# Hybrid decoder layer: windowed attention, gated recurrence, memory cross-attention, gated feed-forward

A Trainium2 kernel in Tile, and a series of changes to it. Each change is traced through the code, then its result is given.

The kernel carries 544 token columns (512 prompt, 32 sample) through one layer, with weights and activations split into a high and a low part for the projection matmuls. Projections are Python generators queued in `line`; `draw` and `need` advance them between pieces of attention work, and `parts_ahead` supplies their weight parts in the order of `wants`. Cross-attention results go through `put_ox` into `ox[half][head]`, and `add_mo` multiplies them by `w_mo`, adds them to `X` and collects sums of squares in `S3`. The feed-forward uses a seven-product block scheme whose operands `B11` to `T4` come from `ffn_parts`, `t_parts` and `gu_rest` for the gate and up projections. Slots and semaphores are derived from tile accesses in program order: a tile takes a slot at its first write and gives it up after its last accessor.

## The inputs

The reference program's inputs, by name, type and shape:

~~~text
x_prompt: float32 [1, 512, 2048]
x_sample: float32 [8, 4, 2048]
state_hgrn: float32 [1, 8, 8, 128, 128]
cache_swa_k: float32 [1, 8, 128, 2, 64]
cache_swa_v: float32 [1, 8, 128, 2, 64]
cache_mem_k: float32 [1, 8, 256, 4, 128]
cache_mem_v: float32 [1, 8, 256, 4, 128]
mem_prompt: float32 [1, 256, 2048]
norm_mix_w: float32 [1, 2048]
w_in: float32 [1, 2048, 5376]
hgrn_lb_logits: float32 [2, 1024]
hgrn_onorm_w: float32 [1, 128]
swa_sinks: float32 [1, 16]
rel_bias: float32 [32, 16]
w_out: float32 [1, 2048, 2048]
norm_xattn_w: float32 [1, 2048]
mem_norm_w: float32 [1, 2048]
w_mq: float32 [1, 2048, 512]
w_mk: float32 [1, 2048, 512]
w_mv: float32 [1, 2048, 512]
w_mo: float32 [1, 512, 2048]
norm_ffn_w: float32 [1, 2048]
w_gate: float32 [1, 2048, 5632]
w_up: float32 [1, 2048, 5632]
w_down: float32 [1, 5632, 2048]
norm_final_w: float32 [2048]
~~~

## The kernel

This version passes the check below. Parts that the changes do not touch are left out, as marked.

~~~python
import math
from collections import deque
from contextlib import ExitStack
from itertools import chain, count, cycle
import concourse.bass as bass
import concourse.tile as tile
from concourse import mybir
from concourse._compat import with_exitstack
F32 = mybir.dt.float32
F32R = mybir.dt.float32r
U8 = mybir.dt.uint8
AF = mybir.ActivationFunctionType
ALU = mybir.AluOpType
AX = mybir.AxisListType
PSUM = bass.MemoryType.PSUM
DRAM = bass.MemoryType.DRAM
P = 128
D = 2048
KD = D // P
TP = 512
DB, DS = 8, 4
TS = DB * DS
TT = TP + TS
H = 8
NH = 16
KV = 2
FF = 5632
NM = 256
MH = 4
MW = MH * P
EPS = 1e-6
NEG = -1.0e30
FFB = (8, 8, 7, 7, 7, 7)
WCH = 8
HALF = ((0, TT // 2), (TT // 2, TT))
XH = ((0, 256), (256, TT))
KORD = tuple(range(8, 16)) + tuple(range(8))
SPLIT = ALU.subtract
@with_exitstack
def hybrid_step(ctx: ExitStack, tc: tile.TileContext, a):
# ... lines 41 to 43 left out
    def pool(name, bufs=1, **kw):
        return ctx.enter_context(tc.tile_pool(name=name, bufs=bufs, **kw))
# ... lines 46 to 49 left out
    xnp = xn_ctx.enter_context(tc.tile_pool(name="xnp", bufs=1, side="right"))
# ... lines 51 to 53 left out
    def ps(name, tag="t"):
        return ps_s.tile([P, 512], F32, tag=tag, name=name, bufs=2 if tag == "s" else 1)
    def acc_tile(name):
        return ps_acc.tile([P, 2, 512], F32, tag="acc", name=name)
    ident = cst.tile([P, P], F32, name="ident")
    dma(ident, a["c_ident"])
    ones = cst.tile([P, P], F32, name="ones")
    nc.gpsimd.memset(ones, 1.0)
    def load_rsqrt():
        tc.keep_in_program_order(
            nc.scalar.preload_act_table_set("natural_log_exp_and_others")
        )
    def rsqrt(out, v, t, preload=True):
        if preload:
            load_rsqrt()
        nc.scalar.activation(out, v, AF.Ln)
        nc.scalar.activation(out, out, AF.Exp, scale=-0.5)
        nc.vector.tensor_mul(t, out, out)
        nc.vector.scalar_tensor_tensor(t, t, -0.5, v, ALU.mult, ALU.mult)
        nc.vector.scalar_tensor_tensor(out, t, 1.5, out, ALU.add, ALU.mult)
    VEC, VT = {}, {}
    def load_vecs(rows_in, name, parts, eng):
        n = sum(x.shape[0] for _, x in parts)
        row = rows_in.tile([n, P], F32, name=name + "_row")
# ... lines 78 to 84 left out
        VT[name] = cst.tile([P, n], F32, name=name)
        nc.vector.tensor_copy(VT[name], pt[:, :n])
    def rows(x):
        return x.rearrange("o (k p) -> (o k) p", p=P)
    def vcol(nm, k):
        t, c = VEC[nm]
        return VT[t][:, c + k : c + k + 1]
    def vcols(nm, k, n):
        t, c = VEC[nm]
        return VT[t][:, c + k : c + k + n]
    def load_part(w, k0, n, n0, width=P):
        m = n * width
        raw = wst.tile([P, WCH * P], F32, tag="raw", name="wraw", bufs=3)
# ... lines 98 to 102 left out
        hi = wst.tile([P, WCH * P], F32R, tag="hi", name="whi")
        lo = wst.tile([P, WCH * P], F32R, tag="lo", name="wlo")
# ... lines 105 to 109 left out
    def stream(w, kr0, chunks, n0, width=P):
        for c0, n in chunks:
            for j, part in enumerate(load_part(w, kr0 + c0, n, n0, width)):
                yield c0 + j, *part
    CK = ((8, 8), (0, 8))
# ... lines 115 to 127 left out
    def halves(t):
        return t.rearrange("p (a c) -> p a c", a=2)
    def xgroups():
        out = []
        for g in range(4):
            xh = xnp.tile([P, 4, TT], F32R, tag=f"xh{g}", name=f"xh{g}")
            xl = xnp.tile([P, 4, TT], F32R, tag=f"xl{g}", name=f"xl{g}")
            out += [(xh[:, j], xl[:, j], xh, xl) for j in range(4)]
        return out
    R = big.tile([P, TT], F32, tag="R", name="R1")
    w_in = a["w_in"][0]
    C_Q, C_F, C_I, C_G = 0, 1024, 2048, 3072
    C_SQ, C_SK, C_SV = 4096, 5120, 5248
    xT_d = dpool.tile([P, KD, TT], F32, name="xT_d")
    xn1 = xgroups()
    xp = a["x_prompt"][0].rearrange("(t p) d -> p t d", p=P)
    NX = 4
    DC = D // NX
    masks = cst.tile([P, 8, P // 2], U8, name="masks")
    with tc.tile_pool(name="ini", bufs=1) as ini:
        load_vecs(ini, "vec0", [("mix", rows(a["norm_mix_w"]))], dma)
        relx = ini.tile([33, NH], F32, name="relx")
        nc.gpsimd.memset(relx[32:33], 1.0)
        dma2(relx[:32], a["rel_bias"])
        oh = ini.tile([33, 3 * P], F32, name="oh")
        dma2(oh, a["c_oh"])
        ssp = ini.tile([P, 5, NX], F32, name="ssp")
        nc.gpsimd.memset(ssp, 0.0)
        xas = {}
        xsa = ini.tile([TS, D], F32, name="xsa")
        dma(xsa, a["x_sample"].rearrange("b t d -> (b t) d"))
        for c in (2, 3, 0, 1):
            xas[c] = ini.tile([P, 4, DC], F32, name=f"xa{c}")
# ... lines 161 to 167 left out
        xss = ini.tile([P, KD, TS], F32, name="xss")
        nc.scalar.copy(xss, pt)
        dma2(xT_d[:, :, TP:], xss)
        xsw = ini.tile([P, KD, TS], F32, name="xsw")
# ... lines 172 to 181 left out
        for n, k in enumerate(KORD):
# ... lines 183 to 193 left out
            xsp = ini.tile([P, TP], F32, tag="xsp", name="xsp", bufs=9)
# ... lines 195 to 199 left out
        def first_norm():
            for c in (2, 3, 0, 1):
                for t in range(5):
                    n = P if t < 4 else TS
                    sq = ini.tile([P, DC], F32, tag="sq", name="sq", bufs=2)
# ... lines 205 to 212 left out
            v1 = ini.tile([P, 5], F32, name="v1")
            nc.vector.tensor_reduce(v1, ssp, AX.X, ALU.add)
            nc.vector.tensor_scalar(v1, v1, 1.0 / D, EPS, ALU.mult, ALU.add)
            r1 = ini.tile([P, 5], F32, name="r1")
            rsqrt(r1, v1, ini.tile([P, 5], F32, name="r1t"))
            pt = ps("r_ps")
            pt2 = ps("r2_ps")
            for t in range(5):
                n = P if t < 4 else TS
                dg = ini.tile([P, P], F32, tag="dg", name="dg", bufs=2)
# ... lines 223 to 234 left out
        es_ = ini.tile([NH, 3 * P], F32, name="e_sb")
        nc.scalar.copy(es_, pe[:NH, : 3 * P])
        e_d = dpool.tile([NH, 3 * P], F32, name="e_d")
# ... lines 238 to 240 left out
        with tc.issue_after(spill.ins):
            mf = ini.tile([P, 8, P // 2], F32, name="mf")
# ... lines 243 to 257 left out
    M = [big.tile([P, 4, TT], F32, tag=f"res{g}", name=f"mix{g}") for g in range(4)]
    def mixt(k):
        return M[k // 4][:, k % 4, :]
    def in_tile(n0, parts=None):
        acc = acc_tile("in_ps")
        gemm(acc, w_in, 0, CK, n0, xn1, HALF, parts)
        return acc[:, :, : TT // 2]
    line = deque()
    wants = deque()
    made = set()
    def parts_ahead(late=None):
        before = []
        for i in count():
            if i == late:
                yield from before
                before = []
            if not wants:
                break
            w, n0, k0, n, width = wants.popleft()
            now = [(k0 + j, *p) for j, p in enumerate(load_part(w, k0, n, n0, width))]
            yield from before
            before = now
        yield from before
    wparts = parts_ahead()
    def add_in(name, n0, done):
        wants.extend((w_in, n0, k0, n, P) for k0, n in CK)
        def run():
            acc = acc_tile("in_ps")
            for j in range(KD):
                k, hi, lo = next(wparts)
                xh, xl = xn1[k][:2]
                for wt, xt, at in ((hi, xh, 0), (hi, xl, 1), (lo, xh, 2)):
                    for i, (b, e) in enumerate(HALF):
                        nc.tensor.matmul(
                            acc[:, i, : e - b], wt, xt[:, b:e],
                            start=j + at == 0, stop=j == KD - 1 and at == 2,
                        )
                    yield
            done(acc[:, :, : TT // 2])
            made.add(name)
        line.append(run())
    def draw(n):
        while n > 0 and line:
            try:
                next(line[0])
                n -= 1
            except StopIteration:
                line.popleft()
    def need(name):
        while name not in made:
            draw(1)
    HD = 64
    NB = TP // P
    def softmax(s, w, keys, n, pool_, tag):
        nm = pool_.tile([P, n], F32, tag=tag + "nm", name=tag + "nm", bufs=3)
        den = pool_.tile([P, n], F32, tag=tag + "den", name=tag + "den", bufs=3)
# ... lines 314 to 325 left out
    hg = hg_ctx.enter_context(tc.tile_pool(name="hg", bufs=1))
    hgs = hg_ctx.enter_context(tc.tile_pool(name="hgs", bufs=1))
    sc_ctx = ExitStack()
    sc = sc_ctx.enter_context(tc.tile_pool(name="swc", bufs=1))
    swp_ctx = ExitStack()
    sw = swp_ctx.enter_context(tc.tile_pool(name="swp", bufs=1))
    flip = sw.tile([P, P], F32, name="flip")
    dma2(flip, a["c_flip"])
    sinks = sw.tile([P, NH], F32, name="sinks")
    dma2(sinks, a["swa_sinks"].to_broadcast([P, NH]))
    kA = hg.tile([P, TT], F32, tag="q", name="kA")
    nc.vector.tensor_tensor(halves(kA), in_tile(C_SK, chain([first_part], first_w)), halves(R), ALU.mult)
    ksm = sc.tile([P, TS], F32, name="ksm")
    nc.scalar.copy(ksm, kA[:, TP:TT])
    vT = hg.tile([P, TT], F32, tag="vT", name="svT", bufs=2)
    nc.vector.tensor_tensor(halves(vT), in_tile(C_SV), halves(R), ALU.mult)
    krow, vrow = (hg.tile([P, NB, P], F32, tag=t, name=n) for t, n in (("kn", "krow"), ("vn", "vrow")))
# ... lines 343 to 347 left out
    kz = sw.tile([P, KV, 2, TP], F32, name="kz")
    nc.gpsimd.memset(kz, 0.0)
    vpad = sw.tile([P, NB, 5 * HD], F32, name="vpad")
# ... lines 351 to 370 left out
    knew = sc.tile([TS, P], F32, name="knew")
    nc.scalar.copy(knew, pn[:TS, P : 2 * P])
    vnew = sc.tile([P, 2, P], F32, name="vnew")
# ... lines 374 to 378 left out
    def swa_tile(i):
        bias_of[i] = sw.tile([P, 2, 2 * P], F32, tag="bias", name="bias", bufs=2)
        src = e_d[:]
        dma2(
            bias_of[i],
            bass.AP(
                tensor=src.tensor, offset=src.offset + 2 * i * 3 * P,
                ap=[[1, P], [3 * P, 2], [1, 2 * P]],
            ),
        )
    def swa_q(i):
        def done(acc):
            nc.vector.scalar_tensor_tensor(
                halves(mixt(i)), acc, HD**-0.5, halves(R), ALU.mult, ALU.mult
            )
        add_in(("sq", i), C_SQ + i * P, done)
    def swa_scores(i, qb):
# ... lines 396 to 402 left out
        s = sw.tile([P, 2, 2 * P + 1], F32, tag="s", name="s", bufs=3)
# ... lines 404 to 408 left out
    def swa_turn(i, qb):
# ... lines 410 to 420 left out
        pT = sw.tile([P, 4, P], F32, tag="pT", name="pT", bufs=2)
# ... lines 422 to 440 left out
    eh = hg.tile([P, H, H], F32, name="eh")
    dma2(eh, a["c_eh"])
    m32 = hg.tile([TS, DB], F32, name="m32")
    dma2(m32, a["c_m32"])
    mq = hg.tile([P, DB, TS], F32, name="mq")
    dma2(mq, a["c_mq"])
    lbm = hg.tile([P, H], F32, name="lbm")
    lb = hg.tile([P, H], F32, name="lb")
    hml = hg.tile([P, H], F32, name="hml")
# ... lines 450 to 460 left out
    onh = hg.tile([P, 1], F32, name="onh")
    nc.vector.tensor_scalar(onh, vcol("on", 0), 0.5, None, ALU.mult)
    ss8 = hg.tile([H, TT], F32, name="ss8")
    nc.vector.memset(ss8, 0.0)
    As = hgs.tile([P, TS], F32, name="As")
    sn = hgs.tile([P, 2, P], F32, name="sn")
    vm = hgs.tile([P, DB, P], F32, name="vm")
    for t in (As, sn, vm):
        nc.gpsimd.memset(t, 0.0)
    sel4 = hgs.tile([P, TS], F32, name="sel4")
    dma2(sel4, a["c_sel4"])
    heads_in = {}
    def add_head(h):
        hc = slice(h, h + 1)
        def done_f(acc):
            f = hg.tile([P, TT], F32, tag="f", name="f", bufs=2)
            nc.vector.tensor_tensor(halves(f), acc, halves(R), ALU.mult)
            nc.scalar.activation(f, f, AF.Tanh, scale=0.5)
            nc.vector.tensor_scalar(f, f, hml[:, hc], lb[:, hc], ALU.mult, ALU.add)
            heads_in["f"] = f
        def done_q(acc):
            heads_in["q"] = q = hg.tile([P, TT], F32, tag="q", name="q")
            nc.vector.tensor_tensor(halves(q), acc, halves(R), ALU.mult)
        def done_v(acc):
            heads_in["v"] = vT = hg.tile([P, TT], F32, tag="vT", name="vT", bufs=2)
            nc.vector.tensor_tensor(halves(vT), acc, halves(R), ALU.mult)
        def done_g(acc):
            g = hg.tile([P, TT], F32, tag="g", name="g")
            nc.vector.tensor_tensor(halves(g), acc, halves(R), ALU.mult)
            sg = hg.tile([P, TT], F32, tag="f", name="sg", bufs=2)
            nc.scalar.activation(sg, g, AF.Tanh, scale=0.5)
            nc.vector.scalar_tensor_tensor(sg, sg, 1.0, g, ALU.add, ALU.mult)
            heads_in["g"] = sg
# ... lines 494 to 501 left out
    def others():
        yield from swa_sample()
        mkp = mem_ctx.enter_context(tc.tile_pool(name="mkp", bufs=1, side="right"))
        keep["kmT"] = mkp.tile([P, MH, NM], F32, name="kmT")
        keep["vm"] = mkp.tile([P, NMT, MW], F32, name="vm_")
        yield from memory_kv(keep["kmT"], keep["vm"])
    pieces = others()
    at = [None]
    def step(acc=None):
        if at[0] is None or acc is not None:
            try:
                at[0] = pieces.send(acc)
            except StopIteration:
                at[0] = ()
    MKV_AT = {("v", 3): "w_mk", ("q", 4): "w_mv", ("v", 5): "w_mk", ("q", 6): "w_mv"}
# ... lines 517 to 519 left out
        def run():
            while at[0] is None:
                step()
            mh, ml = at[0]
            acc = acc_tile("mkv_ps")
            for j in range(KD):
                k, hi, lo = next(wparts)
                for wt, xt_, n in ((hi, mh, 0), (hi, ml, 1), (lo, mh, 2)):
                    nc.tensor.matmul(
                        acc[:, 0], xt_[:, k], wt,
                        start=j + n == 0, stop=j == KD - 1 and n == 2,
                    )
                    yield
            step(acc)
        line.append(run())
    units = [(i, qb) for i in range(8) for qb in range(NB)]
    AHEAD = 2
# ... lines 537 to 557 left out
    sqs = sc.tile([P, 8, TS], F32, name="sqs")
# ... lines 559 to 561 left out
    def swa_sample():
        sws_ctx = ExitStack()
        sw = sws_ctx.enter_context(tc.tile_pool(name="sws", bufs=1))
        relx2 = sw.tile([34, 2, NH], F32, name="relx2")
# ... lines 566 to 568 left out
        ohs = sw.tile([34, DS, P + 4 * TS], F32, tag="t4", name="ohs")
# ... lines 570 to 578 left out
        bs = sw.tile([P, 4, P + TS + 1], F32, name="bias_s")
# ... lines 580 to 583 left out
        kc = sw.tile([P, DB, P], F32, name="kc")
        dma2(kc, a["cache_swa_k"][0].rearrange("b t v d -> t b (v d)"))
        vx = sw.tile([P, DB, P + HD], F32, name="vx")
# ... lines 587 to 593 left out
        kcx = sw.tile([P, DB, P + TS], F32, tag="t5", name="kcx")
# ... lines 595 to 604 left out
        sqw = sw.tile([P, 8, TS], F32, name="sqw")
        dma2(sqw[:HD], sqs[HD:])
        dma2(sqw[HD:], sqs[:HD])
        qbd = sw.tile([P, DB, DS, 2, NH], F32, tag="t4", name="qbd")
# ... lines 609 to 619 left out
        sinkr = sw.tile([P, 1], F32, name="sinkr")
# ... lines 621 to 649 left out
        pT = sw.tile([P, 2, 4, DS, 2, NH], F32, tag="t5", name="spT")
# ... lines 651 to 653 left out
        pn_ = sw.tile([P, 4 * P], F32, name="spn")
# ... lines 655 to 683 left out
    NMT = NM // P
    def memory_kv(kmT, vm_):
        mw_ctx = ExitStack()
        mw = mw_ctx.enter_context(tc.tile_pool(name="mkw", bufs=1))
        for t in range(NMT):
            ts_ = slice(t * P, (t + 1) * P)
            mh = mw.tile([P, KD, P], F32R, tag="mh", name="mh")
            ml = mw.tile([P, KD, P], F32R, tag="ml", name="ml")
            sm = mw.tile([P, KD // 4], F32, tag="sm", name="sm")
            for c in range(KD // 4):
                cs = slice(4 * c, 4 * c + 4)
                mx_ = mw.tile([P, 4 * P], F32, tag="mx", name="mx", bufs=1)
# ... lines 696 to 702 left out
                mt = mw.tile([P, 4, P], F32, tag="mt", name="mt", bufs=1)
# ... lines 704 to 709 left out
                sq = mw.tile([P, 4 * P], F32, tag="mt", name="sq", bufs=1)
                nc.scalar.activation(sq, mx_, AF.Square, accum_out=sm[:, c : c + 1])
            vv = mw.tile([P, 1], F32, tag="vv", name="vv")
            nc.vector.tensor_reduce(vv, sm, AX.X, ALU.add)
            nc.vector.tensor_scalar(vv, vv, 1.0 / D, EPS, ALU.mult, ALU.add)
            rm = mw.tile([P, 1], F32, tag="rm", name="rm")
            rsqrt(rm, vv, mw.tile([P, 1], F32, tag="rmt", name="rmt"))
            for nm in ("p_mem_k", "p_mem_v"):
# ... lines 718 to 720 left out
                else:
                    dst = mw.tile([P, MW], F32, tag="mt", name="km")
# ... lines 723 to 732 left out
    def odd(x, hb):
        return x.rearrange("p (c k h) -> p c k h", k=2, h=hb)[:, :, 1] if hb else x
    def pairs(x, hb):
        return x.rearrange("p (c h) -> p c h", h=hb) if hb else x
    def hgrn_head(h):
        s0 = hgs.tile([P, DB, P], F32, tag="s0", name="s0")
# ... lines 739 to 742 left out
        kp = hg.tile([P, TT], F32, tag="kp", name="kp")
        nc.vector.tensor_scalar(kp, f, -1.0, 1.0, ALU.mult, ALU.add)
        qp = hg.tile([P, TT], F32, tag="qp", name="qp")
# ... lines 746 to 748 left out
        A = hg.tile([P, NB, P], F32, tag="A", name="A")
        pss = ps("hs_ps", "o")
        tot = f
        for lv in range(8):
# ... lines 753 to 793 left out
            nt = hg.tile([P, TT // 2], F32, tag="tot", name="tot", bufs=2)
            nc.vector.tensor_tensor(nt[:, :n], tv[:, :, 0], tv[:, :, 1], ALU.mult)
            if lv == 2:
                tots = hgs.tile([P, DB], F32, tag="tots", name="tots")
# ... lines 798 to 800 left out
        qm = hgs.tile([P, DB, TS], F32, tag="qm", name="qm")
# ... lines 802 to 806 left out
        vn = hg.tile([P, NB, P], F32, tag="vn", name="vn")
        kn = hg.tile([P, NB, P], F32, tag="kn", name="kn")
# ... lines 809 to 826 left out
        S = hg.tile([P, NB, P], F32, tag="S", name="S")
# ... lines 828 to 854 left out
        os_ = hgs.tile([P, P], F32, tag="os", name="os")
# ... lines 856 to 859 left out
        sq = hg.tile([P, TT], F32, tag="kp", name="osq")
# ... lines 861 to 891 left out
    hn = hg_ctx.enter_context(tc.tile_pool(name="hn", bufs=1))
    sel = hn.tile([P, H, P], F32, name="sel")
    dma2(sel, a["c_sel"])
    r8s = [hn.tile([P, TT], F32, name=f"r8{i}") for i in range(2)]
    for t in r8s:
        nc.gpsimd.memset(t, 0.0)
    def head_norms(r8):
        v8 = hn.tile([H, TT], F32, tag="v8", name="v8")
        nc.vector.tensor_scalar(v8, ss8, 1.0 / P, EPS, ALU.mult, ALU.add)
        rsqrt(r8[:H], v8, hn.tile([H, TT], F32, tag="v8t", name="v8t"))
# ... lines 902 to 905 left out
    for g in (2, 3, 0, 1):
# ... lines 907 to 916 left out
        for j in range(0, 4, 2):
# ... lines 918 to 920 left out
            nc.vector.tensor_tensor(
                xl[:, j : j + 2], x, xh[:, j : j + 2].bitcast(F32), SPLIT
            )
    X = [big.tile([P, 4, TT], F32, tag=f"res{g}", name=f"x{g}") for g in range(4)]
    def xt(k):
        return X[k // 4][:, k % 4, :]
    def sumsq(sq_sum, x, first, cols=slice(0, TT)):
        if first:
            nc.scalar.activation(sq_sum[:, cols], x, AF.Square)
            return
        t = small.tile([P, TT], F32, tag="sqt", name="sqt", bufs=2)
        n = cols.stop - cols.start
        nc.scalar.activation(t[:, :n], x, AF.Square)
        nc.vector.tensor_add(sq_sum[:, cols], sq_sum[:, cols], t[:, :n])
    def split_w(x, k, nm, pair, cols=slice(0, TT)):
        xh, xl = pair[:2]
        nc.scalar.activation(xh[:, cols], x, AF.Copy, scale=vcol(nm, k))
        nc.vector.scalar_tensor_tensor(
            xl[:, cols], x, vcol(nm, k), xh[:, cols].bitcast(F32), ALU.mult, SPLIT
        )
    def norm_rows(out, sums):
        for (b, e), s in zip(HALF, sums):
            pt = ps("nr_ps")[:, : TT // 2]
            n = s.shape[1]
            for u in range(n):
                nc.tensor.matmul(pt, ones, s[:, u], start=u == 0, stop=u == n - 1)
            v = small.tile([P, TT], F32, tag="nv", name="nv", bufs=1)[:, : TT // 2]
            nc.vector.tensor_scalar(v, pt, 1.0 / D, EPS, ALU.mult, ALU.add)
            t = small.tile([P, TT], F32, tag="sqt", name="nt", bufs=2)[:, : TT // 2]
            rsqrt(out[:, b:e], v, t)
# ... lines 951 to 954 left out
    S2 = post.tile([P, TT], F32, tag="SS", name="S2")
    wo_ctx = ExitStack()
    wo = wo_ctx.enter_context(tc.tile_pool(name="wo", bufs=1))
    for o in KORD:
        xr = wo.tile([P, TT], F32, tag="xr", name="xr", bufs=2)
# ... lines 960 to 970 left out
    R2 = big.tile([P, TT], F32, tag="R", name="R2")
    ox_ctx = ExitStack()
    oxp = ox_ctx.enter_context(tc.tile_pool(name="oxp", bufs=1))
    xa_ctx = ExitStack()
    xa = xa_ctx.enter_context(tc.tile_pool(name="xa", bufs=1))
    w_mq, w_mo = a["w_mq"][0], a["w_mo"][0]
    QS = P**-0.5
    ox = [
        [[oxp.tile([P, TT // 2], F32R, name=f"ox{c}{h}{t}") for c in "hl"] for h in range(MH)]
        for t in range(2)
    ]
    def xsoftmax(p, sp, n, tag):
        mx = xa.tile([P, n], F32, tag=tag + "m", name="xmx", bufs=2)
        den = xa.tile([P, n], F32, tag=tag + "d", name="xden", bufs=2)
        nc.vector.tensor_reduce(mx, sp, AX.X, ALU.max)
        nc.vector.tensor_scalar(mx, mx, -QS, None, ALU.mult)
        for j in range(n):
            nc.scalar.activation(
                p[:, j], sp[:, j], AF.Exp, bias=mx[:, j : j + 1], scale=QS,
                accum_out=den[:, j : j + 1],
            )
        nc.vector.reciprocal(den, den)
        for j in range(n):
            nc.vector.tensor_scalar(p[:, j], p[:, j], den[:, j : j + 1], None, ALU.mult)
    def put_ox(h, cols, src):
        for half, (b, e) in enumerate(HALF):
            c0, c1 = max(b, cols.start), min(e, cols.stop)
            if c0 < c1:
                xh, xl = (x[:, c0 - b : c1 - b] for x in ox[half][h])
                y = src[:, c0 - cols.start : c1 - cols.start]
                nc.scalar.copy(xh, y)
                nc.vector.tensor_tensor(xl, y, xh.bitcast(F32), SPLIT)
    mqx = xa.tile([P, DB, TS], F32, name="mqx")
    dma2(mqx, a["c_mq"])
    def xsample(qs):
        ck = a["cache_mem_k"][0].rearrange("b (t p) h d -> p b t (h d)", p=P)
        cv = a["cache_mem_v"][0].rearrange("b (t p) h d -> p b t (h d)", p=P)
        def load(src, b):
            t = xa.tile([P, NMT, MW], F32, tag="kv", name="xkv", bufs=3)
            dma(t, src[:, b])
            return t
        sp = ps("xss_ps", "s")
        qms = xa.tile([P, MH, DB, TS], F32, name="xqm")
        for h in range(MH):
            nc.gpsimd.tensor_tensor(
                qms[:, h], qs[:, h, None].to_broadcast([P, DB, TS]), mqx, ALU.mult
            )
        def turned(kn):
            tp = ps("xk_ps")
            for h in range(MH):
                hs = slice(h * P, (h + 1) * P)
                nc.tensor.transpose(tp[:, hs], kn[:, hs], ident)
            kx = xa.tile([P, MH, P], F32, tag="kx", name="xkx", bufs=2)
            nc.scalar.copy(kx, tp.rearrange("p (h m) -> p h m", h=MH))
            return kx
        def scores(b, m, kx):
            for h in range(MH):
                nc.tensor.matmul(
                    sp[h * TS : (h + 1) * TS, m * P : (m + 1) * P], qms[:, h, b], kx[:, h],
                    start=(b == 0 and m == 0), stop=(b == DB - 1 and m == NMT - 1),
                    skip_group_check=True,
                )
        before = None
        kvs = deque(load(ck, b) for b in range(2))
        later = [(ck, b) for b in range(2, DB)] + [(cv, b) for b in range(DB)]
        for b in range(DB):
            kvs.append(load(*later.pop(0)))
            ks = kvs.popleft()
            for m in range(NMT):
                kx = turned(ks[:, m])
                yield
                if before:
# ... lines 1043 to 1046 left out
        p_ = xa.tile([P, 1, NM], F32, tag="p", name="ps_", bufs=2)
# ... lines 1048 to 1054 left out
        pT = xa.tile([P, NMT, P], F32, tag="pT", name="pTs", bufs=2)
        nc.scalar.copy(pT, tp[:, : NMT * P].rearrange("p (m q) -> p m q", m=NMT))
        yield
        po = ps("xso_ps", "s")
        for b in range(DB):
            if later:
                kvs.append(load(*later.pop(0)))
            pm = xa.tile([P, NMT, MH, TS], F32, tag="pm", name="xpm", bufs=2)
            nc.gpsimd.tensor_tensor(
                pm.rearrange("p m h r -> p (m h) r"),
                pT.rearrange("p m (h r) -> p (m h) r", h=MH),
                mqx[:, b, None, :].to_broadcast([P, NMT * MH, TS]),
                ALU.mult,
            )
            vs = kvs.popleft()
            for m in range(NMT):
                for h in range(MH):
                    nc.tensor.matmul(
                        po[h * TS : (h + 1) * TS, :P],
                        pm[:, m, h],
                        vs[:, m, h * P : (h + 1) * P],
                        start=(b == 0 and m == 0), stop=(b == DB - 1 and m == NMT - 1),
                    )
            yield
        os_ = xa.tile([P, P], F32, name="xos")
        nc.vector.tensor_copy(os_, po[:, :P])
        tp = ps("xot_ps")
        nc.tensor.transpose(tp[:, :P], os_, ident)
        for h in range(MH):
            put_ox(h, slice(TP, TT), tp[:, h * TS : (h + 1) * TS])
    qx = {}
    qs = xa.tile([P, MH, TS], F32, name="qs")
    def add_mq(h, half):
        wants.extend((w_mq, h * P, k0, n, P) for k0, n in CK)
        b0, e0 = XH[half]
        def run():
            acc = acc_tile("mq_ps")[:, 0, : e0 - b0]
            for j in range(KD):
                k, hi, lo = next(wparts)
                xh, xl = (x[:, b0:e0] for x in xn2[k][:2])
                for wt, xt_, at in ((hi, xh, 0), (hi, xl, 1), (lo, xh, 2)):
                    nc.tensor.matmul(
                        acc, wt, xt_, start=j + at == 0, stop=j == KD - 1 and at == 2
                    )
                    yield
            if h + half == 1 and half:
                norm_rows(R2, [S2[:, None, b:e] for b, e in HALF])
            q = xa.tile([P, XH[1][1] - XH[1][0]], F32, tag="qx", name="qx", bufs=3)
            qx[h, half] = q[:, : e0 - b0]
            nc.vector.tensor_tensor(qx[h, half], acc, R2[:, b0:e0], ALU.mult)
            if half:
                nc.scalar.copy(qs[:, h], q[:, 2 * P :])
            made.add(("mq", h, half))
        line.append(run())
    xp_of, xpT_of = {}, {}
    def x_scores(h, half):
        sp = ps("xs_ps", "s").rearrange("p (t m) -> p t m", t=2)
        for t in range(2):
            nc.tensor.matmul(
                sp[:, t], qx[h, half][:, t * P : (t + 1) * P], kmT[:, h],
                start=True, stop=True,
            )
        xp_of[h, half] = p_ = xa.tile([P, 2, NM], F32, tag="p", name="p", bufs=2)
        xsoftmax(p_, sp, 2, "x")
    def x_turn(h, half):
        tp, p_ = ps("xt_ps"), xp_of.pop((h, half))
        for m in range(NMT):
            for t in range(2):
                nc.tensor.transpose(
                    tp[:, (2 * m + t) * P : (2 * m + t + 1) * P],
                    p_[:, t, m * P : (m + 1) * P],
                    ident,
                )
        xpT_of[h, half] = pT = xa.tile([P, NMT, 2 * P], F32, tag="pT", name="pT", bufs=2)
        nc.scalar.copy(pT, tp.rearrange("p (m q) -> p m q", m=NMT))
    def x_values(h, half):
        po, pT = ps("xo_ps", "o"), xpT_of.pop((h, half))
        for m in range(NMT):
            nc.tensor.matmul(
                po[:, : 2 * P], vm_[:, m, h * P : (h + 1) * P], pT[:, m],
                start=(m == 0), stop=(m == NMT - 1),
            )
        b0 = XH[half][0]
        put_ox(h, slice(b0, b0 + 2 * P), po[:, : 2 * P])
    wparts = parts_ahead()
    units = [(h, half) for half in (1, 0) for h in range(MH)]
    for u in units:
        add_mq(*u)
    pieces = xsample(qs)
    def x_more(n):
        for _ in range(n):
            next(pieces, None)
    for n, u in enumerate(units):
        need(("mq", *u))
        if n:
            x_turn(*units[n - 1])
            draw(4)
        x_scores(*u)
        draw(14)
        if n:
            x_values(*units[n - 1])
        for _ in range(6 if n >= MH - 1 else 0):
            x_more(1)
            draw(5)
    HT = TT // 2
    KH = KD // 2
    T0, T1 = slice(0, HT), slice(HT, TT)
    def group(p, tag, name, dt=F32, shape=(P, 4, TT)):
        return p.tile(list(shape), dt, tag=tag, name=name)
    def ops_tiles(p, tag, name):
        return group(p, tag, name, F32R, (P, KH, HT))
    def split(hi, lo, src):
        return (
            nc.scalar.copy(hi, src),
            nc.vector.tensor_tensor(lo, src, hi.bitcast(F32), SPLIT),
        )
    x3_d = dpool.tile([P, KD, TT], F32, name="x3_d")
    h_d = dpool.tile([P, FF // P, TT], F32, name="h_d")
    fops = {}
    def x_ops(n, q):
        fops[q] = [ops_tiles(xnp, f"x{c}{n}", q + c) for c in "hl"]
    x_ops(0, "B11")
    x_ops(1, "B21")
    def ffn_w(out, o, t):
        nc.scalar.activation(out, xt(o)[:, t], AF.Copy, scale=vcol("ffn", o))
    def ffn_w_less(out, o, t, y):
        nc.vector.scalar_tensor_tensor(out, xt(o)[:, t], vcol("ffn", o), y, ALU.mult, SPLIT)
    S3 = [post.tile([P, 2, HT], F32, tag=t, name=t) for t in ("SS", "SW")]
    def add_mo(i, half, done=None):
        def run():
            if i not in mo_w:
                mo_w[i] = [next(wparts) for _ in range(MH)]
            acc = acc_tile("mo_ps")
            for k, hi, lo in mo_w[i]:
                xh, xl = ox[half][k]
                for u in range(2):
                    s = slice(u * P, (u + 1) * P)
                    for wt, xt_, at in ((hi, xh, 0), (hi, xl, 1), (lo, xh, 2)):
                        nc.tensor.matmul(
                            acc[:, u, :HT], wt[:, s], xt_,
                            start=k + at == 0, stop=k == MH - 1 and at == 2,
                        )
                        yield
            x = X[i // 2][:, 2 * i % 4 : 2 * i % 4 + 2, (T0, T1)[half]]
            nc.vector.tensor_tensor(x, x, acc[:, :, :HT], ALU.add)
            if i == 0:
                nc.scalar.activation(S3[half], x, AF.Square)
            else:
                t = post.tile([P, 2, HT], F32, tag="sqt", name="sqt", bufs=2)
                nc.scalar.activation(t, x, AF.Square)
                (nc.vector if half else nc.gpsimd).tensor_add(S3[half], S3[half], t)
            if done:
                done(i)
        line.append(run())
    mo_w, late, before = {}, [], []
    def t_parts(i, ts):
        for q, t in zip(("T1", "T2"), ts):
            split(*(t[:, i] for t in fops[q]), t)
    def ffn_parts(i):
        b12, b22, t4 = (t[:, i] for t in late)
        ffn_w(b12, 2 * i, T1)
        ffn_w(b22, 2 * i + 1, T1)
        for u, q in enumerate(("B11", "B21")):
# ... lines 1218 to 1220 left out
            nc.vector.scalar_tensor_tensor(
                lo, xt(o)[:, T0], vcol("ffn", o), hi.bitcast(F32), ALU.mult, SPLIT
            )
        t1 = ap.tile([P, HT], F32, tag="t1", name="t1", bufs=2)
        t2 = ap.tile([P, HT], F32, tag="t2", name="t2")
        ffn_w_less(t1, 2 * i, T0, b12)
        nc.gpsimd.tensor_tensor(t2, b22, t1, ALU.add)
        ffn_w_less(t4, 2 * i + 1, T0, t2)
        if before:
            t_parts(*before.pop())
        before.append((i, (t1, t2)))
        if i % 2:
            dma2(x3_d[:, 2 * i - 2 : 2 * i + 2], X[i // 2])
    for i in range(KH):
        wants.append((w_mo, 2 * i * P, 0, MH, 2 * P))
    wparts = parts_ahead(late=2)
    x_turn(*units[-1])
    x_more(2)
    x_values(*units[-1])
    add_mo(0, 0)
    add_mo(1, 0)
    while len(line) > 0 or next(pieces, 0) is None:
        draw(4)
        x_more(1)
    xa_ctx.close()
    mem_ctx.close()
    xq = ctx.enter_context(tc.tile_pool(name="xq", bufs=1, side="right"))
    late += [group(xq, f"q{n}", f"f{n}", F32, (P, KH, HT)) for n in range(3)]
    ws0 = ctx.enter_context(tc.tile_pool(name="ws0", bufs=2, side="right"))
    ap_ctx = ExitStack()
    ap = ap_ctx.enter_context(tc.tile_pool(name="ap", bufs=1))
    add_mo(0, 1, ffn_parts)
    add_mo(1, 1, ffn_parts)
    for i in range(2, KH):
        add_mo(i, 1)
        add_mo(i, 0, ffn_parts)
    x_ops(2, "T1")
    x_ops(3, "T2")
    while line:
        draw(1)
    t_parts(*before.pop())
    ap_ctx.close()
    ox_ctx.close()
# ... lines 1264 to 1266 left out
    def unit(w1, w2, n0, m, ops, done, hook=None, loaded=None, summed=None):
        c = m * P
        n = w1.shape[1]
        def load(w):
            p = ws if next(raws) % 3 == 2 else ws0
            t = p.tile([P, 2 * WCH * P], F32, tag="raw", name="sraw")
            t = t.rearrange("p (k c) -> p k c", k=n)
            dma(t, w[:, :, n0 : n0 + 2 * c])
            return t[:, :, :c], t[:, :, c:]
        def comb(x, y, op):
            t = wst.tile([P, WCH * P], F32, tag="raw", name="scomb", bufs=3)
            t = t.rearrange("p (k c) -> p k c", k=n)
            return t, nc.gpsimd.tensor_tensor(t, x, y, op)
        A11, A21 = load(w1)
        A12, A22 = load(w2)
        if loaded:
            loaded()
        S1, _ = comb(A21, A22, ALU.add)
        S2, _ = comb(S1, A11, SPLIT)
        S3, last = comb(A21, A11, SPLIT)
        if summed:
            with tc.issue_after(last.ins):
                summed()
        for i, (q, src) in enumerate((
            ("B11", A11), ("B21", A12), ("T2", S2), ("T1", S1),
            ("T3", S3), ("B22", None), ("T4", A22),
        )):
            if src is None:
                src, _ = comb(A12, S2, SPLIT)
            hi = wst.tile([P, WCH * P], F32R, tag="hi", name="shi")
            lo = wst.tile([P, WCH * P], F32R, tag="lo", name="slo")
# ... lines 1298 to 1317 left out
    def add(out, x, y):
        nc.vector.tensor_tensor(out, x, y, ALU.add)
    def less(out, x, y):
        nc.vector.tensor_tensor(out, x, y, SPLIT)
    def gu_unit(w, n0, c, f, *more):
        def last(y, t):
            if f is not None:
                nc.vector.tensor_tensor(y, y, f[:, t], ALU.mult)
        def done(q, acc):
            c11, c12, c21, c22 = (c[:, i, t] for i in range(2) for t in (T0, T1))
            acc = acc[0] if q == "T1" else acc[:, 0]
            if q == "B11":
                nc.scalar.copy(c11, acc)
                nc.scalar.copy(c12, acc)
            elif q == "B21":
                add(c11, c11, acc)
            elif q == "T2":
                add(c12, c12, acc)
            elif q == "T1":
                held.append(acc)
                last(c11, T0)
            elif q == "T3":
                add(c21, c12, acc)
                add(c22, c12, acc)
                less(c22, c22, held[0])
            elif q == "B22":
                add(c12, c12, acc)
                less(c12, c12, held[0])
                last(c22, T1)
            else:
                last(c12, T1)
                add(c21, c21, acc)
                last(c21, T0)
        held = []
        unit(*w, n0, 1, fops.get, done, *more)
    DN = 4
    RING = [(xnp, t) for t in ("xl0", "xh1", "xl1", "xh3", "xl3", "xh2", "xl2")]
    ring = cycle(RING)
    NBLK = FF // P // (2 * DN)
    class Block:
        def __init__(self, f0):
            self.f0 = f0
            self.hA = group(xq, "q2", "hA")
            dma(self.hA, h_d[:, f0 : f0 + DN])
            self.ops = {}
        def load(self):
            self.hB = group(xnp, "xh0", "hB")
            dma(self.hB, h_d[:, self.f0 + DN : self.f0 + 2 * DN])
        def sources(self, i):
            b11, b12, b21, b22 = (x[:, :, t] for x in (self.hA, self.hB) for t in (T0, T1))
            sub = lambda o, x, y: nc.gpsimd.tensor_tensor(o, x, y, SPLIT)
            if i == 0:
                t1 = ws.tile([P, DN, HT], F32, tag="t1", name="t1")
                self.src = dict(B11=b11, B21=b21, T2=b11, T1=t1, T3=b12, B22=b22, T4=b21)
                sub(t1, b12, b11)
            elif i == 1:
# ... lines 1374 to 1378 left out
        def part(self, q):
            t = group(*next(ring), "d" + q, F32R, (P, 2, DN, HT))
            self.ops[q] = t[:, 0], t[:, 1]
            split(*self.ops[q], self.src[q])
        def early(self, i):
            if i == 2:
                self.part("B11")
                self.sources(2)
            elif i == 3:
                self.part("B21")
                self.sources(3)
        def late(self, i):
            if 1 <= i <= 5:
                self.part(("T2", "T1", "T3", "B22", "T4")[i - 1])
    wg, wu = (w.rearrange("(k t p) c -> t p k c", t=2, p=P) for w in (w_gate, w_up))
    R3 = big.tile([P, TT], F32, tag="R", name="R3")
    R3b = R3[:, None, :].to_broadcast([P, 2, TT])
    def gu_rest(i):
        if i == 0:
            for s in (slice(0, 4), slice(4, 8)):
                nc.gpsimd.tensor_tensor(late[0][:, s], late[0][:, s], late[1][:, s], SPLIT)
        else:
            n = (i - 1) // 2
            q = ("T3", "B22", "T4")[n]
            if i % 2:
                fops[q] = [
                    ops_tiles(*((big, f"res{3 - 2 * n - u}") if n < 2 else (xq, f"q{u}")), q)
                    for u in range(2)
                ]
            s = slice((i - 1) % 2 * 4, (i - 1) % 2 * 4 + 4)
            split(*(t[:, s] for t in fops[q]), late[n][:, s])
    for j in range(FF // P // 2):
        t = group(ws, "gu", "gu") if j % 2 or j == 0 else group(xq, "q2", "gu")
        g, u = t[:, :2], t[:, 2:]
        if j == 0:
            u = group(xq, "q2", "gu")[:, 2:]
        def gate(r):
            for _ in range(r):
                nc.vector.tensor_tensor(g, g, R3b, ALU.mult)
            nc.scalar.activation(g, g, AF.Silu)
            nc.gpsimd.tensor_tensor(g, g, R3b, ALU.mult)
        def first_gate(i):
            if i == 2:
                norm_rows(R3, S3)
            elif i == 6:
                gate(1)
# ... lines 1425 to 1430 left out
        if end:
            blk = Block(0)
            def summed():
                blk.sources(0)
                blk.sources(1)
        gu_unit(wu, 2 * j * P, u, None, *((blk.early, blk.load, summed) if end else () if j else (first_gate,)))
        for t in (T0, T1):
            nc.vector.tensor_tensor(u[:, :, t], u[:, :, t], g[:, :, t], ALU.mult)
        dma2(h_d[:, 2 * j : 2 * j + 2], u)
    load_rsqrt()
    XG = tuple((big, f"res{3 - n}") for n in range(4))
    AG = ((xq, "q0"), (xq, "q1"), (ws, "gu"))
    AQ = ("B11", "T2", "T1", "T3")
    sums = []
    def load_x():
        for o4 in range(KD // 4):
            X[o4] = group(*XG[o4], f"x3{o4}")
            dma(X[o4], x3_d[:, 4 * o4 : 4 * o4 + 4])
            if o4 < 3:
                t = group(*AG[o4], "sums", F32, (P, 4, 2, HT))
                sums.append({q: t[:, i] for i, q in enumerate(AQ)})
            else:
                tags = ((post, "sqt"), (post, "sqt"), (post, "nv"), (big, "R"))
                sums.append({
                    q: p.tile([P, 2, HT], F32, tag=t, name="sums", bufs=1 + (t == "sqt"))
                    for q, (p, t) in zip(AQ, tags)
                })
    def x_sum(o4, n, eng):
        x = X[o4]
        x11, x12, x21, x22 = (x[:, 2 * i : 2 * i + 2, t] for i in range(2) for t in (T0, T1))
        p1, p6, p5, p7 = (sums[o4][q] for q in AQ)
        y, z = (
            (x11, p1), (p6, p1), (x12, p6), (x12, p5), (x22, p5), (p7, p6), (x21, p7), (x22, p7),
        )[n]
        eng.tensor_tensor(y, y, z, ALU.add)
    def x_sums(o4, i):
        for n in (i,) if i < 6 else (6, 7):
            x_sum(o4, n, nc.vector)
    def down_unit(b, o4, blk, *more):
        def done(q, acc):
            x = X[o4]
            x11, x12, x21, x22 = (x[:, 2 * i : 2 * i + 2, t] for i in range(2) for t in (T0, T1))
            y = dict(sums[o4], B21=x11, B22=x12, T4=x21)[q]
            for y, acc in zip((y[:, 0], y[:, 1]), acc) if q == "T1" else ((y, acc),):
                if b == 0 and q in AQ:
                    nc.scalar.copy(y, acc)
                else:
                    add(y, y, acc)
            if b == NBLK - 1 and o4 == KD // 4 - 1:
                for n in dict(B21=(0,), T2=(1,), T1=(2, 4), T3=(5,), B22=(3, 7), T4=(6,)).get(q, ()):
                    x_sum(o4, n, nc.gpsimd if n in (0, 4, 7) else nc.vector)
        f0 = blk.f0
        w1, w2 = (
# ... lines 1484 to 1490 left out
    def last_h(i):
        if i == 2:
            hh, hl = group(xnp, "xh0", "hh", F32R), group(xq, "q2", "hl", F32R)
            hp.extend((hh[:, j], hl[:, j]) for j in range(nf))
        if i > 1 and i % 2 == 0 and i // 2 <= nf // 2:
            hr = ws.tile([P, 2, TT], F32, tag="t1", name="hr")
            j = i - 2
            dma(hr, h_d[:, f1 + j : f1 + j + 2])
            for u in range(2):
                split(*hp[j + u], hr[:, u])
    for b in range(NBLK):
        for o4 in range(KD // 4):
# ... lines 1503 to 1509 left out
                def summed():
                    nxt.sources(0)
                    nxt.sources(1)
                more = nxt.early, None, summed
            elif o4 and b == NBLK - 1:
                def late(i, o4=o4):
                    x_sums(o4 - 1, i)
                    if o4 == 1:
                        last_h(i)
# ... lines 1519 to 1523 left out
    SF = post.tile([P, TT], F32, tag="SS", name="SF")
    YT = [next(ring) for _ in range(5)]
    xws = group(*next(ring), "xw")
    for half, (b0, e0) in enumerate(XH):
# ... lines 1528 to 1556 left out
        rf, vf, rft = (
            post.tile([P, 3], F32, tag=t, name=t, bufs=2) for t in ("rf", "vf", "rft")
# ... lines 1559 to 1580 left out
def rel_bucket(n):
    if n < 16:
        return n
    return min(31, 16 + int(math.log(n / 16) / math.log(8) * 16))
def shape_constants(np):
# ... lines 1586 to 1631 left out
    c["c_sel4"] = np.tile(np.eye(TS, dtype=np.float32), (4, 1))
# ... lines 1633 to 1638 left out
_INS = [
# ... lines 1640 to 1644 left out
_OUTS = [
# ... lines 1646 to 1656 left out
def kernel(**inputs):
# ... lines 1658 to 1664 left out
    for name, arr in given.items():
        arrays[f"in_{name}_dram"] = arr
        aps[name] = nc.dram_tensor(
            f"in_{name}_dram", arr.shape, mybir.dt.from_np(arr.dtype), kind="ExternalInput"
        ).ap()
    for name, shape in _OUTS:
        aps[name] = nc.dram_tensor(f"out_{name}_dram", shape, F32, kind="ExternalOutput").ap()
# ... lines 1672 to 1676 left out
~~~

## The check

Each version is built for the chip and then run in the instruction-level simulator with its race detector on. The run must end, and the outputs must be finite and agree with the reference within bounds. A version can fail by a data race (a PSUM bank conflict among them), a semaphore race, a deadlock, NaN or inf, wrong values, a read of memory that it has not written, or a refusal by the build. The simulator fills memory that was never written with NaN and refuses most reads of bytes that still belong to an earlier tile. Tile gives a tile its slot at its first write; tiles of one tag take their slots in the order in which the code first writes them, while other ready work may be reordered; a deadlock over slots is found when the kernel is built.

## Change 1, to the kernel above

~~~diff
--- before.py
+++ after.py
@@ -1007,7 +1007,7 @@
         cv = a["cache_mem_v"][0].rearrange("b (t p) h d -> p b t (h d)", p=P)
         def load(src, b):
             t = xa.tile([P, NMT, MW], F32, tag="kv", name="xkv", bufs=3)
-            dma(t, src[:, b])
+            dma2(t, src[:, b])
             return t
         sp = ps("xss_ps", "s")
         qms = xa.tile([P, MH, DB, TS], F32, name="xqm")
@@ -1031,11 +1031,8 @@
                     skip_group_check=True,
                 )
         before = None
-        kvs = deque(load(ck, b) for b in range(2))
-        later = [(ck, b) for b in range(2, DB)] + [(cv, b) for b in range(DB)]
         for b in range(DB):
-            kvs.append(load(*later.pop(0)))
-            ks = kvs.popleft()
+            ks = load(ck, b)
             for m in range(NMT):
                 kx = turned(ks[:, m])
                 yield
@@ -1057,8 +1054,6 @@
         yield
         po = ps("xso_ps", "s")
         for b in range(DB):
-            if later:
-                kvs.append(load(*later.pop(0)))
             pm = xa.tile([P, NMT, MH, TS], F32, tag="pm", name="xpm", bufs=2)
             nc.gpsimd.tensor_tensor(
                 pm.rearrange("p m h r -> p (m h) r"),
@@ -1066,7 +1061,7 @@
                 mqx[:, b, None, :].to_broadcast([P, NMT * MH, TS]),
                 ALU.mult,
             )
-            vs = kvs.popleft()
+            vs = load(cv, b)
             for m in range(NMT):
                 for h in range(MH):
                     nc.tensor.matmul(
@@ -1202,7 +1197,7 @@
             else:
                 t = post.tile([P, 2, HT], F32, tag="sqt", name="sqt", bufs=2)
                 nc.scalar.activation(t, x, AF.Square)
-                (nc.vector if half else nc.gpsimd).tensor_add(S3[half], S3[half], t)
+                nc.gpsimd.tensor_add(S3[half], S3[half], t)
             if done:
                 done(i)
         line.append(run())
@@ -1234,14 +1229,13 @@
     for i in range(KH):
         wants.append((w_mo, 2 * i * P, 0, MH, 2 * P))
     wparts = parts_ahead(late=2)
+    add_mo(0, 1)
+    add_mo(1, 1)
     x_turn(*units[-1])
-    x_more(2)
+    while next(pieces, 0) is None:
+        pass
+    draw(14)
     x_values(*units[-1])
-    add_mo(0, 0)
-    add_mo(1, 0)
-    while len(line) > 0 or next(pieces, 0) is None:
-        draw(4)
-        x_more(1)
     xa_ctx.close()
     mem_ctx.close()
     xq = ctx.enter_context(tc.tile_pool(name="xq", bufs=1, side="right"))
@@ -1249,8 +1243,8 @@
     ws0 = ctx.enter_context(tc.tile_pool(name="ws0", bufs=2, side="right"))
     ap_ctx = ExitStack()
     ap = ap_ctx.enter_context(tc.tile_pool(name="ap", bufs=1))
-    add_mo(0, 1, ffn_parts)
-    add_mo(1, 1, ffn_parts)
+    add_mo(0, 0, ffn_parts)
+    add_mo(1, 0, ffn_parts)
     for i in range(2, KH):
         add_mo(i, 1)
         add_mo(i, 0, ffn_parts)
@@ -1394,10 +1388,7 @@
     R3 = big.tile([P, TT], F32, tag="R", name="R3")
     R3b = R3[:, None, :].to_broadcast([P, 2, TT])
     def gu_rest(i):
-        if i == 0:
-            for s in (slice(0, 4), slice(4, 8)):
-                nc.gpsimd.tensor_tensor(late[0][:, s], late[0][:, s], late[1][:, s], SPLIT)
-        else:
+        if i:
             n = (i - 1) // 2
             q = ("T3", "B22", "T4")[n]
             if i % 2:
@@ -1406,6 +1397,8 @@
                     for u in range(2)
                 ]
             s = slice((i - 1) % 2 * 4, (i - 1) % 2 * 4 + 4)
+            if q == "T3":
+                less(late[0][:, s], late[0][:, s], late[1][:, s])
             split(*(t[:, s] for t in fops[q]), late[n][:, s])
     for j in range(FF // P // 2):
         t = group(ws, "gu", "gu") if j % 2 or j == 0 else group(xq, "q2", "gu")
~~~

The change drops prefetching of the sample K/V tiles and loads them through `dma2`, finishes `xsample` before projecting half 1 ahead of half 0 for pairs 0 and 1, puts both `S3` additions on `nc.gpsimd`, and moves the T3 subtraction. Two things are to be checked: whether every column of `ox[1]` is written before `add_mo(0, 1)` reads it, and whether `late[0]` loses `late[1]` exactly once before its `split`.

`units` runs half 1 first, so `x_values(h, 1)` for all four heads is traced at `n` = 1 to 4. Each calls `put_ox` for columns 256 to 511, which fills 272 to 511 of `ox[1][h]`. Columns 512 to 543 come from `put_ox(h, slice(TP, TT), ...)` at the end of `xsample`, and that generator is exhausted before `draw(14)` traces the first matmuls of `add_mo(0, 1)`. The later `x_values(3, 0)` writes columns 0 to 255, all in `ox[0]`. All 272 columns of each `ox[1]` tile therefore precede their readers.

`late[0]` has `KH` = 8 entries in its middle dimension. Step 0 no longer subtracts. Steps 1 and 2 both give `q` = "T3", with `s` = 0:4 and 4:8, and each `less` stands directly before the `split` of its slice. Every entry loses `late[1]` once, and `late[1]` is only read.

`S3` also holds: `add_mo(0, 1)` and `add_mo(0, 0)` write each half with `AF.Square` before any addition, and `nc.gpsimd` already served `S3[0]` from the same pool.

Verdict: it passes the check.

Result: the version passed the check.

## Change 2, to the kernel above

~~~diff
--- before.py
+++ after.py
@@ -1249,8 +1249,8 @@
     ws0 = ctx.enter_context(tc.tile_pool(name="ws0", bufs=2, side="right"))
     ap_ctx = ExitStack()
     ap = ap_ctx.enter_context(tc.tile_pool(name="ap", bufs=1))
-    add_mo(0, 1, ffn_parts)
-    add_mo(1, 1, ffn_parts)
+    add_mo(0, 0, ffn_parts)
+    add_mo(1, 0, ffn_parts)
     for i in range(2, KH):
         add_mo(i, 1)
         add_mo(i, 0, ffn_parts)
~~~

The change makes the two `add_mo` calls with `ffn_parts` for pairs 0 and 1, made after `ap` is opened, name half 0 instead of half 1. Two things are to be checked: whether each half of `X` for pairs 0 and 1 receives its `w_mo` product exactly once before `ffn_parts` reads it, and whether `S3[1]` is written by an `i == 0` call before any `tensor_add` reads it.

`add_mo(0, 0)` and `add_mo(1, 0)` are already queued before `xa_ctx.close()`, and each runs `nc.vector.tensor_tensor(x, x, acc[:, :, :HT], ALU.add)` on the `T0` columns. The edited calls add the same half 0 product again. The loop `for i in range(2, KH)` supplies half 1 only from pair 2. Pairs 0 and 1 thus receive half 0 twice and half 1 never, and `ffn_parts` reads their `T1` columns without the product. These are wrong numbers in written memory, which only a comparison of outputs can show.

`S3[1]` is the tile tagged "SW". Its only plain write is `nc.scalar.activation(S3[half], x, AF.Square)` under `if i == 0`, and no call `add_mo(0, 1)` remains. The first access is made by `add_mo(2, 1)`, which takes the `else` branch and runs `tensor_add(S3[half], S3[half], t)` on `nc.vector`. That instruction reads the unwritten accumulator, whose bytes still belong to earlier tiles.

The read is refused during the run, before any output is compared. A chip would sum leftovers into the norm.

Verdict: it reads memory that it has not written, or goes out of bounds.

Result: the version read memory that it had not written, or went out of bounds.

~~~text
RuntimeError: Attempt to read data for sbuf tensor SW_11153 (id: 1143) accessed memory that's potentially conflicting with
  - eh_684 (line 441, id: 105)
  - vn_7944 (line 807, id: 825)
~~~

## Change 3, on top of change 1

~~~diff
--- before.py
+++ after.py
@@ -1243,8 +1243,8 @@
     ws0 = ctx.enter_context(tc.tile_pool(name="ws0", bufs=2, side="right"))
     ap_ctx = ExitStack()
     ap = ap_ctx.enter_context(tc.tile_pool(name="ap", bufs=1))
-    add_mo(0, 0, ffn_parts)
-    add_mo(1, 0, ffn_parts)
+    add_mo(0, 1, ffn_parts)
+    add_mo(1, 1, ffn_parts)
     for i in range(2, KH):
         add_mo(i, 1)
         add_mo(i, 0, ffn_parts)
~~~

The change makes the two `add_mo` calls with `ffn_parts` for pairs 0 and 1, made after `ap` is opened, name half 1 instead of half 0. Two things are to be checked: whether `S3[0]` is written by an `i == 0` call before any `tensor_add` reads it, and whether each half of `X` for pairs 0 and 1 receives its `w_mo` product exactly once.

`S3[0]` is the tile tagged "SS", a tag that `S2` in the same pool used before it. Its only plain write is `nc.scalar.activation(S3[half], x, AF.Square)` under `if i == 0` with `half` = 0. The version it starts from made that call as `add_mo(0, 0, ffn_parts)`. Now pair 0 is named only in `add_mo(0, 1)` and `add_mo(0, 1, ffn_parts)`, which both write `S3[1]`. The first access to `S3[0]` is in `add_mo(2, 0, ffn_parts)`, where `nc.gpsimd.tensor_add(S3[half], S3[half], t)` reads the accumulator before anything has written it. The bytes still belong to `S2`, so the read is refused.

The loop `for i in range(2, KH)` gives half 0 only to pairs 2 to 7. Pairs 0 and 1 therefore add the half 1 product twice and the half 0 product never, and `ffn_parts` reads unfinished `T0` columns. That second fault lies in written memory and would show only in the outputs.

The refused read stops the run first. On a chip the old sums in `S2` would enter the norm.

Verdict: it reads memory that it has not written, or goes out of bounds.

Result: the version read memory that it had not written, or went out of bounds.

~~~text
RuntimeError: Attempt to read data for sbuf tensor SS_11152 (id: 1142) accessed memory that's potentially conflicting with
  - S2_8191 (line 955, id: 846)
~~~

## Change 4, on top of change 1

~~~diff
--- before.py
+++ after.py
@@ -1397,8 +1397,6 @@
                     for u in range(2)
                 ]
             s = slice((i - 1) % 2 * 4, (i - 1) % 2 * 4 + 4)
-            if q == "T3":
-                less(late[0][:, s], late[0][:, s], late[1][:, s])
             split(*(t[:, s] for t in fops[q]), late[n][:, s])
     for j in range(FF // P // 2):
         t = group(ws, "gu", "gu") if j % 2 or j == 0 else group(xq, "q2", "gu")
~~~

The change removes from `gu_rest` the `less` call that subtracts `late[1]` from `late[0]` ahead of the T3 `split`. Two things are to be checked: whether `late[0]` holds the difference that the T3 product of `gu_unit` needs when `split` fills `fops["T3"]`, and whether `late[1]` holds the operand that the B22 product needs when `split` fills `fops["B22"]`.

`ffn_parts` unpacks `late` as `b12, b22, t4`, and `ffn_w(b12, 2 * i, T1)` fills `late[0]` with the plain block B12. In the version it starts from, the removed `less` at steps 1 and 2 was the only subtraction of `late[1]` from it, because `if i:` leaves step 0 empty. The `split` at those steps, with `s` = 0:4 and 4:8, now puts B12 itself into `fops["T3"]`. `unit` multiplies T3 by `S3`, which `comb(A21, A11, SPLIT)` forms as A21 - A11. That product needs B12 - B22, as `done` uses it in `add(c21, c12, acc)` and `add(c22, c12, acc)`.

`late[1]` is filled by `ffn_w(b22, 2 * i + 1, T1)`, and steps 3 and 4 split it into `fops["B22"]` unchanged. The B22 product, taken with A12 - S2, has its right operand, so this place holds.

The T3 product carries an extra (A21 - A11)·B22, a full-sized term. It reaches both token halves of the second tile of a pair, then `h_d` and the down projection. All reads are of written, ordered memory, so the run ends with wrong token outputs.

Verdict: it gives wrong values.

Result: the version gave wrong values.

~~~text
output 0 (1, 512, 2048): relative error 4.783e-01 (under 2e-2 is asked for); farthest at (0, 450, 1820): 1.1732975244522095 for -1.4911928176879883
output 1 (8, 4, 2048): relative error 4.783e-01 (under 2e-2 is asked for); farthest at (4, 1, 561): 0.1722491830587387 for -2.016935348510742
output 2 (1, 1, 8, 128, 128): relative error 1.196e-06 (under 2e-2 is asked for); farthest at (0, 0, 0, 50, 27): -0.8346057534217834 for -0.8346124887466431
output 3 (1, 1, 128, 2, 64): relative error 4.553e-07 (under 2e-2 is asked for); farthest at (0, 0, 97, 1, 5): -0.6512272357940674 for -0.6512299180030823
output 4 (1, 1, 128, 2, 64): relative error 4.516e-07 (under 2e-2 is asked for); farthest at (0, 0, 84, 1, 61): -2.7807505130767822 for -2.7807528972625732
[cut]
~~~

## Change 5, to the kernel above

~~~diff
--- before.py
+++ after.py
@@ -976,8 +976,8 @@
     w_mq, w_mo = a["w_mq"][0], a["w_mo"][0]
     QS = P**-0.5
     ox = [
-        [[oxp.tile([P, TT // 2], F32R, name=f"ox{c}{h}{t}") for c in "hl"] for h in range(MH)]
-        for t in range(2)
+        [[oxp.tile([P, TT // 2], F32R, name=f"ox{c}{h}") for c in "hl"] for h in range(MH)]
+        for _ in range(2)
     ]
     def xsoftmax(p, sp, n, tag):
         mx = xa.tile([P, n], F32, tag=tag + "m", name="xmx", bufs=2)
@@ -1007,7 +1007,7 @@
         cv = a["cache_mem_v"][0].rearrange("b (t p) h d -> p b t (h d)", p=P)
         def load(src, b):
             t = xa.tile([P, NMT, MW], F32, tag="kv", name="xkv", bufs=3)
-            dma(t, src[:, b])
+            dma2(t, src[:, b])
             return t
         sp = ps("xss_ps", "s")
         qms = xa.tile([P, MH, DB, TS], F32, name="xqm")
~~~

The change drops the half index from the names of the `ox` tiles, so both halves use the same names, and issues the sample K/V loads through `dma2`. Two things are to be checked: whether `oxp` gives `ox[0]` and `ox[1]` separate slots for as long as both are in use, and whether each `dma2` load into a `kv` slot waits for that slot's last reader.

`oxp` is opened with `bufs=1`, and the `ox` tiles give no `tag=`, so each is tagged by its name. Sixteen tiles now share eight tags of one slot. `x_values(0, 1)` fills `xo_ps`, which takes the only slot of PSUM tag "o", and calls `put_ox` for columns 256 to 511. For half 0, `nc.scalar.copy(xh, y)` writes columns 256 to 271 and `ox[0][0]` takes the `oxh0` slot. For half 1, the same line first writes `ox[1][0]` and needs that slot.

The slot frees only after the last accessor of `ox[0][0]`: the `put_ox` of `x_values(0, 0)`, then the half 0 matmuls of `add_mo`. `x_values(0, 0)` needs the "o" slot, which the first `xo_ps` holds until the waiting copy has read it. The circle is closed, and reordering cannot open it.

The `kv` loads are no part of it. `load` still makes a tile of tag "kv" with three slots, and its first write waits for the earlier tile's transposes or matmuls, whichever call issues the transfer. The build ends in a deadlock.

Verdict: it deadlocks.

Result: the version deadlocked.

~~~text
DeadlockException: Deadlock detected!
Tile oxh0_10089 (needed by I-10320, InstTensorCopy from kernel.py::1001) is waiting for a slot of tag 'oxh0' (without tag= or offset=, a tile's tag is its name) of pool 'oxp' (bufs=1); all of that tag's slots are held by oxh0_10081.
Tile xo_ps_10406 (needed by I-10407, InstMatmult from kernel.py::1133) is waiting for a slot of tag 'o' of pool 'ps_s' (bufs=1); all of that tag's slots are held by xo_ps_10315.
Tile pT_10628 (needed by I-10629, InstTensorCopy from kernel.py::1129) is waiting for a slot of tag 'pT' (without tag= or offset=, a tile's tag is its name) of pool 'xa' (bufs=2); all of that tag's slots are held by pT_10373, pT_10464.
[cut]
~~~

## Change 6, to the kernel above

~~~diff
--- before.py
+++ after.py
@@ -1031,11 +1031,8 @@
                     skip_group_check=True,
                 )
         before = None
-        kvs = deque(load(ck, b) for b in range(2))
-        later = [(ck, b) for b in range(2, DB)] + [(cv, b) for b in range(DB)]
         for b in range(DB):
-            kvs.append(load(*later.pop(0)))
-            ks = kvs.popleft()
+            ks = load(ck, b)
             for m in range(NMT):
                 kx = turned(ks[:, m])
                 yield
@@ -1055,10 +1052,8 @@
         pT = xa.tile([P, NMT, P], F32, tag="pT", name="pTs", bufs=2)
         nc.scalar.copy(pT, tp[:, : NMT * P].rearrange("p (m q) -> p m q", m=NMT))
         yield
-        po = ps("xso_ps", "s")
+        po = ps("xso_ps", "o")
         for b in range(DB):
-            if later:
-                kvs.append(load(*later.pop(0)))
             pm = xa.tile([P, NMT, MH, TS], F32, tag="pm", name="xpm", bufs=2)
             nc.gpsimd.tensor_tensor(
                 pm.rearrange("p m h r -> p (m h) r"),
@@ -1066,7 +1061,7 @@
                 mqx[:, b, None, :].to_broadcast([P, NMT * MH, TS]),
                 ALU.mult,
             )
-            vs = kvs.popleft()
+            vs = load(cv, b)
             for m in range(NMT):
                 for h in range(MH):
                     nc.tensor.matmul(
@@ -1394,10 +1389,7 @@
     R3 = big.tile([P, TT], F32, tag="R", name="R3")
     R3b = R3[:, None, :].to_broadcast([P, 2, TT])
     def gu_rest(i):
-        if i == 0:
-            for s in (slice(0, 4), slice(4, 8)):
-                nc.gpsimd.tensor_tensor(late[0][:, s], late[0][:, s], late[1][:, s], SPLIT)
-        else:
+        if i:
             n = (i - 1) // 2
             q = ("T3", "B22", "T4")[n]
             if i % 2:
@@ -1406,6 +1398,8 @@
                     for u in range(2)
                 ]
             s = slice((i - 1) % 2 * 4, (i - 1) % 2 * 4 + 4)
+            if q == "T3":
+                less(late[0][:, s], late[0][:, s], late[1][:, s])
             split(*(t[:, s] for t in fops[q]), late[n][:, s])
     for j in range(FF // P // 2):
         t = group(ws, "gu", "gu") if j % 2 or j == 0 else group(xq, "q2", "gu")
~~~

The change loads each sample K/V tile where it is used, takes the `xso_ps` accumulator from PSUM tag `o` instead of `s`, and moves the T3 subtraction into later `gu_rest` steps. Two things are to be checked: whether `xso_ps` and the `xo_ps` tiles of `x_values` never need the `o` slot at the same time, and whether `late[0]` loses `late[1]` exactly once before its `split`.

PSUM tag "o" has one slot, since `ps` gives two only to "s". `xso_ps` is written by the V matmuls and last read by `nc.vector.tensor_copy(os_, po[:, :P])`. Those matmuls need `pm` tiles built from the finished `pT` and `mqx`, and V tiles of tag "kv"; both tags serve `xsample` alone. `xo_ps` is written by two matmuls from `vm_` and an earlier `pT`, and last read by `put_ox`, whose `ox` tiles each have their own tag. Neither tile's release needs the other, so where both want the slot the later one waits and no circle forms. Each V tile's matmuls follow its load, and three "kv" slots turn over as they finish.

`gu_rest` does nothing at step 0 now. Step 1 gives `q` = "T3" with `s` = 0:4 and step 2 the same `q` with `s` = 4:8, which together cover the `KH` = 8 entries of `late[0]`. Each `less` precedes the `split` of its own slice, so every entry loses `late[1]` once. `late[1]` is only read, and its own `split` follows at steps 3 and 4.

Verdict: it passes the check.

Result: the version passed the check.

## Change 7, to the kernel above

~~~diff
--- before.py
+++ after.py
@@ -1007,7 +1007,7 @@
         cv = a["cache_mem_v"][0].rearrange("b (t p) h d -> p b t (h d)", p=P)
         def load(src, b):
             t = xa.tile([P, NMT, MW], F32, tag="kv", name="xkv", bufs=3)
-            dma(t, src[:, b])
+            dma2(t, src[:, b])
             return t
         sp = ps("xss_ps", "s")
         qms = xa.tile([P, MH, DB, TS], F32, name="xqm")
@@ -1057,8 +1057,6 @@
         yield
         po = ps("xso_ps", "s")
         for b in range(DB):
-            if later:
-                kvs.append(load(*later.pop(0)))
             pm = xa.tile([P, NMT, MH, TS], F32, tag="pm", name="xpm", bufs=2)
             nc.gpsimd.tensor_tensor(
                 pm.rearrange("p m h r -> p (m h) r"),
@@ -1066,7 +1064,7 @@
                 mqx[:, b, None, :].to_broadcast([P, NMT * MH, TS]),
                 ALU.mult,
             )
-            vs = kvs.popleft()
+            vs = load(cv, b)
             for m in range(NMT):
                 for h in range(MH):
                     nc.tensor.matmul(
@@ -1249,8 +1247,8 @@
     ws0 = ctx.enter_context(tc.tile_pool(name="ws0", bufs=2, side="right"))
     ap_ctx = ExitStack()
     ap = ap_ctx.enter_context(tc.tile_pool(name="ap", bufs=1))
-    add_mo(0, 1, ffn_parts)
-    add_mo(1, 1, ffn_parts)
+    add_mo(0, 0, ffn_parts)
+    add_mo(1, 0, ffn_parts)
     for i in range(2, KH):
         add_mo(i, 1)
         add_mo(i, 0, ffn_parts)
~~~

The change loads sample K/V through `dma2`, loads each V tile inside the value loop instead of taking it from `kvs`, and makes two later `add_mo` calls name half 0. Two things are to be checked: whether the V tiles left in `kvs` free their `kv` slots for the new loads, and whether both halves of `X` and `S3` receive pairs 0 and 1 exactly once.

`later` holds six K and eight V loads, and `kvs` starts with two K tiles. The K loop appends eight loads and pops eight K tiles, so two V tiles remain in `kvs`. Nothing reads them, and a tile's release depends on its accessors, here only its own transfer. A Python reference holds no slot. All three `kv` slots become free for `load(cv, b)`, so this place holds and costs only two unused transfers.

`add_mo(0, 0)` and `add_mo(1, 0)` run before `xa_ctx.close()`, and the edited calls name half 0 again. Pairs 0 and 1 of `X` get the half 0 product twice and the half 1 product never. For `S3[1]`, tagged "SW", the write under `if i == 0` would need `add_mo(0, 1)`, which no longer exists. `add_mo(2, 1)` is first to touch it, with `tensor_add(S3[half], S3[half], t)` on `nc.vector`, and so reads a tile that nobody wrote.

Its bytes still belong to earlier tiles, and the read is refused while the run is under way. The wrong `X` would show only in the outputs, so the read is met first.

Verdict: it reads memory that it has not written, or goes out of bounds.

Result: the version read memory that it had not written, or went out of bounds.

~~~text
RuntimeError: Attempt to read data for sbuf tensor SW_11157 (id: 1145) accessed memory that's potentially conflicting with
  - eh_684 (line 441, id: 105)
  - vn_7944 (line 807, id: 825)
~~~
